# A change to a kernel

A Trainium2 kernel in raw Bass. Each change is traced through the code before it is run; then its result is given, and at the end why.

## The inputs

From the reference program:

~~~python
D_MODEL = 1024
BATCH = 1
SEQ = 256
DEPTH = 2
DEC_BATCH = 1
DEC_SEQ = 64
PAST_LEN = 512
CHUNK = 64
N_EVEN = (DEPTH + 1) // 2
N_ODD = DEPTH // 2
EPS = 1e-6
A_HEADS = 8
A_HEAD_DIM = 64
A_W = A_HEADS * A_HEAD_DIM
IDX_HEADS = 4
IDX_DIM = 64
TOPK_MAX = 256
Q_BLOCK = 64
N_BUCKETS = 32
MAX_DISTANCE = 128
B_HEADS = 4
B_KEY_DIM = 64
B_VAL_DIM = 128
B_KW = B_HEADS * B_KEY_DIM
B_VW = B_HEADS * B_VAL_DIM
B_GATE_RANK = 16
B_GATE_TAU = 16.0
C_HEADS = 8
C_HEAD_DIM = 128
C_W = C_HEADS * C_HEAD_DIM
CONV_WIDTH = 4
CONV_CH = 3 * C_W
D_FF = 2816
EVEN_SIZES = (A_W, A_W, A_W, IDX_HEADS * IDX_DIM, IDX_DIM, IDX_HEADS, B_KW, B_KW, B_VW, B_VW, B_GATE_RANK)
EVEN_IN = 3 * A_W + IDX_HEADS * IDX_DIM + IDX_DIM + IDX_HEADS + 2 * B_KW + 2 * B_VW + B_GATE_RANK
ODD_SIZES = (CONV_CH, C_W, C_HEADS, C_HEADS)
ODD_IN = CONV_CH + C_W + 2 * C_HEADS
kernel_name = 'streaming_dsa_gla_gdn_macaron_step'
~~~

The reference program's inputs, by name, type and shape:

~~~text
x_prompt: float32 [1, 256, 1024]
x_sample: float32 [1, 64, 1024]
cache_attn_k: float32 [1, 1, 512, 8, 64]
cache_attn_v: float32 [1, 1, 512, 8, 64]
cache_idx_k: float32 [1, 1, 512, 64]
state_gla: float32 [1, 1, 4, 64, 128]
state_delta: float32 [1, 1, 8, 128, 128]
state_conv: float32 [1, 1, 3, 3072]
ffn_norm: float32 [2, 2, 1024]
ffn_w_gate: float32 [2, 2, 1024, 2816]
ffn_w_up: float32 [2, 2, 1024, 2816]
ffn_w_down: float32 [2, 2, 2816, 1024]
mix_norm: float32 [2, 1024]
ev_w_in: float32 [1, 1024, 3412]
ev_q_norm: float32 [1, 64]
ev_k_norm: float32 [1, 64]
rel_bias: float32 [32, 8]
ev_gate_w2: float32 [1, 16, 256]
ev_gate_b2: float32 [1, 256]
ev_gla_norm: float32 [1, 128]
ev_w_out: float32 [1, 1024, 1024]
od_w_in: float32 [1, 1024, 4112]
od_conv_w: float32 [1, 4, 3072]
od_a_log: float32 [1, 8]
od_dt_bias: float32 [1, 8]
od_norm: float32 [1, 128]
od_w_out: float32 [1, 1024, 1024]
~~~

## The kernel

This version passes the check below. Parts that the changes do not touch are left out, as marked.

~~~python
from contextlib import ExitStack
import concourse.bass as bass
from concourse import mybir
ALU = mybir.AluOpType
ACT = mybir.ActivationFunctionType
F32 = mybir.dt.float32
F32R = mybir.dt.float32r
AX = mybir.AxisListType.X
P = 128
D = 1024
KT = D // P
TP, TS = 256, 64
T = TP + TS
ARENA_N = 53080
RB_N = 29408
CH = 64
NCH = T // CH
PAST = 512
FF = 2816
FT = FF // P
# ... lines 21 to 31 left out
C_H, C_D, C_PAIRS = 8, 128, 4
# ... lines 33 to 47 left out
OD_TILES = [t for a in (8, 10, 12, 14, 0, 2, 4, 6, 16, 18, 20, 22, 24, 26, 28, 30) for t in (a, a + 1)]
N_OD = len(OD_TILES)
N_CONV = 24
GU_FFN = [0, 22 + 14, 22 + 14 + 22, 22 + 14 + 22 + 22 + 16]
GU_EV = 22
GU_OD = 80
DN_FFN = [0, 12, 20, 32]
DN_EV, DN_OD = 8, 28
CHUNK_ORDER = (0, 4, 1, 2, 3)
# ... lines 57 to 74 left out
def build(nc, I, O):
    with ExitStack() as ctx:
        def sb(name, shape):
            return ctx.enter_context(nc.sbuf_tensor(name, shape, F32))
        def sem(name):
            return ctx.enter_context(nc.semaphore(name))
        PS = ctx.enter_context(nc.psum_tensor("PS", [P, 8 * 512], F32))
# ... lines 82 to 92 left out
        def rounded(name, at, *dims):
            return nc.alloc_sbuf_tensor_at(name, [P, *dims], F32R, offset=arena_at + 4 * at)
# ... lines 95 to 97 left out
        dn, dn_at = place("dn", 2, FT * 128)
        RA, RA_at = place("RA", 7040)
        RB, RB_at = place("RB", RB_N)
        ident, _ = place("ident", P)
        ones, _ = place("ones", P)
        cols, _ = place("cols", 226)
        rs, _ = place("rs", 1280)
        oT = hT[:, :, :]
# ... lines 106 to 111 left out
        def bank(b, n=512, at=0):
            return PS[:, b * 512 + at:b * 512 + at + n]
        def banks(b, m, n):
            return PS[:, b * 512:(b + m) * 512].rearrange("p (a c) -> p a c", a=m)[:, :, 0:n]
        HALO = 4
        def padded(b):
            return PS[:, b * 512:b * 512 + NCH * (CH + HALO)].rearrange("p (c w) -> p c w", w=CH + HALO)
        def view(t, at, *dims):
            n = 1
            for d in dims:
                n *= d
            flat = t[:, at:at + n]
            if len(dims) == 1:
                return flat
            names = "abcd"[:len(dims)]
            return flat.rearrange(f"p ({' '.join(names)}) -> p {' '.join(names)}",
                                  **{n_: d for n_, d in zip(names, dims)})
# ... lines 129 to 167 left out
        bd_at = n
# ... lines 169 to 192 left out
        gdm = view(RB, l_at + 640, B_PAIRS, T)
        gdl = view(RB, l_at + 1280, B_PAIRS, T)
# ... lines 195 to 201 stand in the diff
        lev = view(RB, n, 6, P); n += 768
        maskI = view(RB, n, P); n += P
        rows8 = view(RB, n, 4, T); n += 4 * T
        gl = view(RB, n, C_H, NCH); n += C_H * NCH
        es8 = view(RB, n, C_H, NCH); n += C_H * NCH
        colG = view(RB, n, 2, NCH, C_PAIRS); n += 40
        egc = view(RB, n, NCH, C_PAIRS); n += 20
        ncol = view(RB, n, NCH, C_PAIRS); n += 20
        kcol = view(RB, n, NCH, C_PAIRS); n += 20
        vcol = view(RB, n, NCH, C_PAIRS); n += 20
        klc = view(RB, n, NCH, C_PAIRS); n += 20
        hcol = view(RB, n, 4, 10); n += 40
# ... lines 214 to 242 stand in the diff
        gated = view(rs, 640, 2, T)
        def group(g):
            return (kv, qv)[g // 2][:, 2 * (g % 2):2 * (g % 2) + 2, :, :].rearrange("p a c e -> p (a c e)")
# ... lines 246 to 249 left out
        def Sg(i):
# ... lines 251 to 260 stand in the diff
            return (S_odd, Sd[:, 0, :, :], S_odd, Sd[:, 0, :, :], S_sample)[c]
# ... lines 262 to 271 left out
        C_FFN, C_MIX, C_GLA, C_OD, C_B2, C_QN, C_KN = 0, 32, 48, 49, 50, 52, 53
        C_CONV, C_ST = 54, 150
# ... lines 274 to 276 left out
        gu_half, gu_done = sem("gu_half"), sem("gu_done")
        dn_half, dn_done = sem("dn_half"), sem("dn_done")
        x_upd = sem("x_upd")
        scaled, tanh_done, act_mid, act_done, act_split = (sem(s) for s in (
# ... lines 281 to 286 left out
        params_in, x_in, caches_in, small_in, out_sem = (sem(s) for s in (
            "params_in", "x_in", "caches_in", "small_in", "out_sem"))
        pool_step, dve_step, act_step = sem("pool_step"), sem("dve_step"), sem("act_step")
        wo_hi, wo_lo, o_hi, o_lo = sem("wo_hi"), sem("wo_lo"), sem("o_hi"), sem("o_lo")
# ... lines 291 to 344 left out
        names = ("ev_evac kct_pe kct_evac kw_pe kw_evac idx_prep raw raw_used comb comb_used qk_read gspread "
                 "gnormed dwi_ready hsq hsum qk_rstd q_ready k_ready gate_pe gate_used g_neg g_ln g_args "
                 "g_exps bds_ready zero ktr ktok_evac vtr vtok_evac ga_pe abd_ready vp_pe vk_evac kl_pe "
# ... lines 348 to 357 stand in the diff
        def _(sp):
# ... lines 359 to 431 left out
        def _(pe):
# ... lines 433 to 491 left out
            def project_out(base_dn, base_x, wo, lo_before, out_hi, out_lo, first):
                for m in range(KT):
# ... lines 494 to 497 left out
                    out = bank(4 + m % 2, T)
# ... lines 499 to 505 stand in the diff
                            pe.wait_ge(o_lo, 3)
                        mm(out, w_hi, out_hi[:, k, :], start=(i == 0), stop=False)
                        mm(out, w_hi, out_lo[:, k, :], start=False, stop=False)
# ... lines 509 to 514 left out
            def project_odd(t):
# ... lines 516 to 521 left out
                for k in range(KT):
# ... lines 523 to 526 left out
                    w_hi, w_lo = (w_mix[:, j, part, k * P:(k + 1) * P] for part in range(2))
# ... lines 528 to 533 left out
            def project_in(n, t, h_lo_, evac):
                for j in range(2):
                    if t + j >= 4:
                        pe.wait_ge(evac, t + j - 3)
                    for k in range(KT):
# ... lines 539 to 542 left out
                        w_hi, w_lo = (w_mix[:, j, part, k * P:(k + 1) * P] for part in range(2))
# ... lines 544 to 700 left out
                def turn(b):
                    if b == 0:
                        pe.wait_ge(s["gnormed"], 1)
                    pe.wait_ge(s["p_ready"], b + 1)
                    if b in (2, 3):
                        pe.wait_ge(s["pt_evac"], b)
                    nk = CH * (b + 1)
                    for kt, bk in enumerate(PTB[b]):
                        w = min(P, nk - kt * P)
                        for p in range(A_PAIRS):
                            ins = tr(bank(bk)[0:w, p * P:(p + 1) * P], logit(b)[:, p, kt * P:kt * P + w], ident[:, :])
                    ins.then_inc(s["pt_pe"], 1)
# ... lines 713 to 779 left out
            def odd():
                gates()
                for t in range(N_OD):
# ... lines 783 to 804 left out
                    if t in (17, 18):
# ... lines 806 to 811 stand in the diff
                    if t == 30:
                        value_rows(2)
                    if t >= N_CONV:
# ... lines 815 to 819 left out
                    if t == 31:
# ... lines 821 to 827 stand in the diff
                for k in range(KT):
                    pe.wait_ge(x_upd, X_OD - KT + k + 3)
                    ins = mm(bank(4, T)[0:40, :], wab[:, k, :], xT[:, k, :], start=(k == 0), stop=(k == KT - 1))
                ins.then_inc(o["ab_pe"], 1)
            def gate_columns():
                pe.wait_ge(o["g_rows"], 1)
                for w in range(2):
                    for c in range(NCH):
                        at = (w * NCH + c) * 8
# ... lines 837 to 903 left out
            def inverse_tu(m):
# ... lines 905 to 922 left out
                ins.then_inc(o["u_pe"], 1)
            def value_rows(c):
                if c == 0:
                    pe.wait_ge(o["silu"], N_CONV)
                if c == 2:
                    pe.wait_ge(o["kk_used"], 2 * NCH)
                if c >= 3:
                    pe.wait_ge(o["vt_evac"], c - 2)
# ... lines 931 to 1004 stand in the diff
                    rows = P if i < 2 else TS
# ... lines 1006 to 1019 left out
        def _(sc):
            act_ = sc.activation
            steps = [0]
            def link(ins):
                steps[0] += 1
                ins.then_inc(act_step, 1)
                sc.wait_ge(act_step, steps[0])
            def copy(out, in_, scale=1.0):
                return act_(out, in_, ACT.Copy, scale=scale)
            def prologue():
                rows = [(0, 32, 0, I["ffn_norm"].rearrange("a b (k p) -> (a b k) p", p=P)),
# ... lines 1031 to 1094 left out
            def split_mix(n, t, halves=(0, 1)):
                j = t % 2
                sc.wait_ge(gu_loaded[n % 2], 32 * (n // 2 + 1))
                if t < 2:
                    sc.wait_ge(lo_done, halves_before(1 if n < GU_OD else 3, 0))
                raw = gu[:, n % 2, :].rearrange("p (k c) -> p k c", k=KT)[:, :, j * P:(j + 1) * P]
                for half in halves:
                    if t >= 2 and half == 0:
                        sc.wait_ge(mix_half, t - 1 + (0 if n < GU_OD else N_EV))
                    elif t >= 2:
                        sc.wait_ge((gu_half, gu_done)[j], n)
                    copy(w_mix[:, j, 0, half * 512:(half + 1) * 512].rearrange("p (k c) -> p k c", k=4),
                         raw[:, 4 * half:4 * half + 4, :]).then_inc(mix_hi, 1)
# ... lines 1108 to 1147 left out
            def split_out(base_dn, m, wo):
                n = base_dn + m
                sc.wait_ge(dn_loaded[n % 2], 16 * (n // 2 + 1))
                if m >= 2:
# ... lines 1152 to 1158 stand in the diff
                for p in range(A_PAIRS):
                    sc.wait_ge(s["kct_pe"], p + 1)
                    copy(kcT[:, p, :], bank(p)).then_inc(s["kct_evac"], 1)
                sc.wait_ge(s["kct_pe"], 5)
                copy(kiT[0:IDX_D, TP:TP + PAST], bank(7)[0:IDX_D, :])
                copy(kiT[IDX_D:P, TP:TP + PAST], bank(7)[0:IDX_D, :]).then_inc(s["kct_evac"], 1)
# ... lines 1165 to 1280 left out
            def odd():
# ... lines 1282 to 1311 left out
                def decay(c):
                    link(act_(Dm[:, c, :, :], Dm[:, c, :, :], ACT.Abs))
                    act_(Dm[:, c, :, :], Dm[:, c, :, :], ACT.Exp, scale=-1.0).then_inc(o["dexp"], 1)
# ... lines 1315 to 1324 left out
                def first_u(c):
                    sc.wait_ge(o["u1_pe"], c + 1)
                    copy(uT[:, c, :, :], bank(7 if c < 2 else 5).rearrange("p (a c) -> p a c", a=4)).then_inc(o["u1_evac"], 1)
                def y_out(m):
                    sc.wait_ge(o["y_pe"], m + 1)
                    if m >= 2:
                        sc.wait_ge(o["u_pe"], m - 1)
                    copy(yT[:, m % 2, :, :], bank(4).rearrange("p (a c) -> p a c", a=4)).then_inc(o["y_evac"], 1)
                def value_out(c):
                    if c == 0:
                        sc.wait_ge(o["bm"], 25)
                    sc.wait_ge(o["vt_pe"], c + 1)
# ... lines 1337 to 1342 stand in the diff
                    if 1 <= t <= N_CONV:
                        silu_tanh(t - 1)
                    if t + 2 < N_OD:
# ... lines 1346 to 1364 left out
                    if t == 11:
                        sc.wait_ge(o["recip"], 2)
                        act_(hcol[:, 0:2, :], hcol[:, 0:2, :], ACT.Sqrt).then_inc(o["rstd"], 1)
                    if 12 <= t < 17:
                        first_u(t - 12)
                    if 13 <= t < N_CONV:
                        y_out(t - 13)
                    if t == 13:
# ... lines 1373 to 1378 stand in the diff
                    if t == 30:
                        value_out(2)
                    if t >= N_CONV:
                        for m in (11 + 2 * (t - N_CONV), 12 + 2 * (t - N_CONV)):
                            if m < 25:
                                y_out(m)
# ... lines 1385 to 1427 stand in the diff
                    for half in range(2):
                        sc.wait_ge(pro_pe, 7 + 2 * i + half + 1)
                        copy(ytok[0:n_, i, half * 512:(half + 1) * 512], bank(2 * i + half)[0:n_, :])\
# ... lines 1431 to 1450 left out
        def _(ve):
            tt, ts, stt, cp = ve.tensor_tensor, ve.tensor_scalar, ve.scalar_tensor_tensor, ve.tensor_copy
            steps = [0]
            def link(ins):
                steps[0] += 1
                ins.then_inc(dve_step, 1)
                ve.wait_ge(dve_step, steps[0])
# ... lines 1458 to 1543 left out
            def open_odd():
                ve.memset(PS[:, 0:2048].rearrange("p (b w) -> p b w", w=512)[:, :, 1:HALO], 0.0)
                ve.wait_ge(small_in, 96)
                tt(wab, wab, cols[:, C_MIX + 8:C_MIX + 16].unsqueeze(2).to_broadcast([P, KT, 40]), ALU.mult)\
                    .then_inc(o["odd_open"], 1)
            def split_out(base_dn, m, wo, before):
                for half in range(2):
# ... lines 1551 to 1557 stand in the diff
                    if m in (2, 4):
                        split_out(base_dn, m // 2 + 1, wo, before)
                    if m == 6:
                        split(1 if base_dn == DN_EV else 3, gu, 0, 0, 0)
                    ve.wait_ge((dn_half, dn_done)[m % 2], half_count(base_dn, m))
                    tt(xT[:, m, :], bank(4 + m % 2, T), xT[:, m, :], ALU.add).then_inc(x_upd, 1)
# ... lines 1564 to 1777 left out
            def odd():
                g = [growv(i)[0:C_H, :] for i in range(4)]
                def by_pair(col):
                    return col.rearrange("p c (g a) -> p c g a", g=2)
                def sums_by_pair(first):
                    return hcol[:, first:first + 2, :].rearrange("p g (a c) -> p c g a", a=2)
                def scale(t):
                    ve.wait_ge((gu_half, gu_done)[t % 2], GU_OD + t // 2 + 1)
                    raw = padded(odd_bank(t))[:, :, HALO:]
                    by_token = rstd.rearrange("p (c t) -> p c t", t=CH)
                    if t < N_CONV:
                        tt(raw, raw, by_token, ALU.mult).then_inc(o["scaled"], 1)
                    else:
                        if t == N_CONV:
                            ve.wait_ge(o["qe"], NCH)
                        tt(zT[:, t - N_CONV, :].rearrange("p (c t) -> p c t", t=CH), raw, by_token, ALU.mult)\
                            .then_inc(o["z_evac"], 1)
                def conv(t):
                    tile_ = OD_TILES[t]
# ... lines 1797 to 1803 stand in the diff
                        if back < 3:
                            link(ins)
                    ins.then_inc(o["conv"], 1)
                def silu(t):
                    ve.wait_ge(o["th"], t + 1)
# ... lines 1809 to 1814 stand in the diff
                    tt(g[3], bank(4, T)[32:32 + C_H, :], rstd[32:32 + C_H, :], ALU.mult).then_inc(s["g_neg"], 1)
                def gate_sums():
                    ve.wait_ge(s["g_ln"], 2)
                    ve.wait_ge(o["masks"], 1)
# ... lines 1819 to 1821 left out
                    ts(g[3], g[3], 0.5, 0.5, ALU.mult, ALU.add).then_inc(o["g_rows"], 1)
# ... lines 1823 to 1844 left out
                def head_sum(g_):
                    ve.wait_ge(o["sum"], g_ + 1)
                    at = bank(7 if g_ < 2 else 5)[:, 10 * g_:10 * g_ + 10]
# ... lines 1848 to 1893 left out
                for t in range(N_OD):
# ... lines 1895 to 1915 left out
                    if 14 <= t < N_CONV:
                        update(t - 14)
                    if t in (17, 18):
# ... lines 1919 to 1977 stand in the diff
            ve.sem_inc(act_split, 2)
# ... lines 1979 to 1986 left out
        def _(po):
            steps = [0]
            def link(ins):
                steps[0] += 1
                ins.then_inc(pool_step, 1)
                po.wait_ge(pool_step, steps[0])
            def store(dst, src):
                po.dma_start(dst, src).then_inc(out_sem, 16)
# ... lines 1995 to 2036 left out
            def split_mix(n, t):
                j = t % 2
                raw = gu[:, n % 2, :].rearrange("p (k c) -> p k c", k=KT)[:, :, j * P:(j + 1) * P]
                for half in range(2):
                    w = slice(half * 512, (half + 1) * 512)
                    po.wait_ge(mix_hi, mix_halves(n) + 2 * j + half + 1)
                    po.tensor_tensor(w_mix[:, j, 1, w].rearrange("p (k c) -> p k c", k=4),
                                     raw[:, 4 * half:4 * half + 4, :],
                                     w_mix[:, j, 0, w].bitcast(F32).rearrange("p (k c) -> p k c", k=4),
                                     ALU.subtract).then_inc(mix_lo, 1)
            def split_out(base_dn, m, wo, before):
# ... lines 2048 to 2054 stand in the diff
                split_mix(GU_EV + t // 2, t)
                if t == 1:
                    po.memset(view(RA, 2560, 1280), 0.0).then_inc(s["zero"], 1)
                    po.memset(view(RA, 0, 2560), 0.0).then_inc(s["zero"], 1)
# ... lines 2059 to 2062 left out
            po.wait_ge(gu_done, GU_EV + len(EV_LOADS))
# ... lines 2064 to 2071 left out
            split_out(DN_EV, 0, ev_wo, 0)
            squares_of(NORM_FFN[1], X_FFN[1])
            po.wait_ge(x_upd, X_FFN[1] + 2)
# ... lines 2075 to 2081 stand in the diff
            for par in range(2):
                h = slice(par * CH, (par + 1) * CH)
# ... lines 2084 to 2086 left out
            for i in range(6):
                m = 1 << i
                part = lev[:, i, :].rearrange("p (n r) -> p n r", r=2 * m)[:, :, 0:m]
# ... lines 2090 to 2092 left out
                ins = sel(out=part, in_=part, compare_op=ALU.is_ge, fill=0.0, base=2 * m - 1,
                          pattern=[[2 * m, P // (2 * m)], [0, m]], channel_multiplier=-1)
                if i < 5:
# ... lines 2096 to 2101 stand in the diff
            def level_mask(m):
                c = m % NCH
# ... lines 2104 to 2110 stand in the diff
                    po.wait_ge(o["dexp"], c + 2)
                    masked(At[:, c, :, :], Dm[:, c, :, :], maskI.unsqueeze(1), o["am"])
# ... lines 2113 to 2119 left out
                    level_mask(t - 12)
                if t >= N_CONV:
# ... lines 2122 to 2137 stand in the diff
            store(O["y_sample"][0], ytok[0:TS, 2, :])
            po.wait_ge(out_sem, 16 * 14)
# ... lines 2140 to 2154 left out
    ins = {name: nc.dram_tensor(f"in_{name}", arrays[f"in_{name}"].shape, F32, kind="ExternalInput").ap()
           for name in INPUTS}
# ... lines 2157 to 2160 left out
~~~

## The check

Each version is built for the chip and then run in the instruction-level simulator with its race detector on. The run must end, and the outputs must be finite and agree with the reference within bounds. A version can fail by a data race, a semaphore race, a deadlock, NaN or inf, wrong values, a read of memory that it has not written, or a refusal by the build. The simulator fills memory that was never written with NaN and refuses most reads of bytes that still belong to an earlier tile.

## Change 1, to the kernel above

~~~diff
--- before.py
+++ after.py
@@ -195,7 +195,7 @@
         vp = pr[:, T_V:T_V + 4, :].rearrange("p a b -> p (a b)").rearrange("p (u e) -> p u e", e=P)
         n = high_at
         Sd = view(RB, n, 2, C_H, P); n += 2048
-        cst = view(RB, n, 24, 6); n += 144
+        cst = view(RB, n, 2, 3, 24); n += 144
         dm_at = n
         wab = view(RB, n, KT, 40)
         Dm = view(RB, n, NCH, C_PAIRS, P); n += 2560
@@ -214,29 +214,31 @@
         ocol = view(RB, n, NCH, 4); n += 20
         assert n <= RB_N, n
         n = 0
-        vnew = view(RB, n, C_PAIRS, 2, P)
-        Rr = view(RB, n + 1024, C_PAIRS, P)
-        S_sample = view(RB, n + 1536, C_H, P)
+        vnew = view(RB, n, C_PAIRS, P)
+        Rr = view(RB, n + 512, C_PAIRS, P)
+        S_sample = view(RB, n + 1024, C_H, P)
+        squared = view(RB, n + 2048, 2, P)
         n += KT * T
+        zT = view(RB, n, 8, T)
+        expG = view(RB, n, 8, T)
+        od_o_hi = rounded("od_o_hi", RB_at + n, KT, T); n += 8 * T
+        vv = view(RB, n, C_PAIRS, NCH, P); n += 2560
         kv = view(RB, n, C_PAIRS, NCH, P); n += 2560
-        vv = view(RB, n, C_PAIRS, NCH, P); n += 2560
-        zT = view(RB, n, 8, T)
-        expG = view(RB, n, 8, T); n += 8 * T
         uT = view(RB, n, NCH, C_PAIRS, P); n += 2560
         At = view(RB, n, NCH, C_PAIRS, P); n += 2560
-        Kl = view(RB, n, NCH, C_PAIRS, P)
-        csr = view(RB, n, 24 * P); n += 2560
+        Kl = view(RB, n, NCH, C_PAIRS, P); n += 2560
         Lm = view(RB, n, NCH, C_PAIRS, P); n += 2560
         Vb = Lm
+        csr = view(RB, n, 2, P); n += 2 * P
         assert n <= SPLIT_N, n
         qv = view(RA, 4480, C_PAIRS, NCH, P)
         tT = view(RA, 1280, NCH, C_PAIRS, P)
         cring = view(RA, 0, 4, T)
         S_odd = view(RA, 0, C_H, P)
-        sqO = view(RA, 1024, 512)
-        zth = view(RA, 1920, 8, T)
+        unit = view(RA, 1024, C_PAIRS, P)
         yT = dn[:, 1, 1280:2304].rearrange("p (s a c) -> p s a c", s=2, a=C_PAIRS)
         sq4 = view(rs, 0, 4 * T)
+        S_decayed = view(rs, 0, C_H, P)
         vbx = pr[:, T_VB:T_VB + 4, :].rearrange("p a b -> p (a b)").rearrange("p (a c e) -> p a c e", a=2, e=P)
         ytok = view(RA, 0, 3, D)
         tanh_g = view(rs, 0, 2, T)
@@ -251,10 +253,11 @@
             return Sg5 if i == 5 else Sgs[:, i if i < 5 else 5, :, :]
         ev_o_hi = rounded("ev_o_hi", RB_at, KT, T)
         ev_o_lo = rounded("ev_o_lo", RB_at + T_QB * T, KT, T)
-        ev_wo = (rounded("ev_wo0", RB_at + bd_at + 320, 2, 2048), rounded("ev_wo1", RA_at, 2, 2048))
-        od_o_hi = rounded("od_o_hi", RA_at + 1920, KT, T)
+        ev_wo = tuple((rounded(f"ev_wo_hi{i}", at, 2048), rounded(f"ev_wo_lo{i}", at + 2048, 2048))
+                      for i, at in enumerate((RB_at + bd_at + 320, RA_at)))
         od_o_lo = rounded("od_o_lo", hT_at, KT, T)
-        od_wo = (rounded("od_wo0", RB_at + 5120, 2, 2048), rounded("od_wo1", RB_at + dm_at, 2, 2048))
+        od_wo = ((rounded("od_wo_hi0", RB_at + 5120, 2048), rounded("od_wo_lo0", RA_at + 1920, 2048)),
+                 (rounded("od_wo_hi1", RB_at + dm_at, 2048), rounded("od_wo_lo1", RB_at + dm_at + 2048, 2048)))
         def state_before(c):
             return (Sd[:, 0, :, :], S_odd, Sd[:, 0, :, :], S_odd, Sd[:, 1, :, :])[c]
         def state_after(c):
@@ -348,10 +351,10 @@
                  "su_pe sg_ready go_pe go_evac gsq gsum grecip grstd sil_t ob_ready qk_pe l_done nmx exps_done "
                  "p_ready pt_pe pt_evac pv_pe pv_evac bias_out bias_in")
         s = {k: sem("ev_" + k) for k in names.split()}
-        names = ("scaled tap z_evac odd_open ab_pe conv th silu zero_v masks g_rows col_pe cols_ready row_pe row_used dexp "
+        names = ("scaled tap z_evac odd_open ab_pe conv th silu masks g_rows col_pe cols_ready row_pe row_used dexp "
                  "sq sum recip rstd am lev0 kk_pe kk_used kt_evac vt_pe vt_evac t1 u1_pe u1_evac bm y_pe y_evac "
-                 "t_pe u_pe t_upd u_upd cs_pe cs_evac eg qe ks_pe r_ready vn_pe vn_evac o_pe s_pe s_upd osq osum "
-                 "orecip orstd osp zt og")
+                 "t_pe u_pe t_upd u_upd cs_pe cs_evac eg qe ks_pe r_ready vn_pe vn_evac o_pe s_pe s_upd osum "
+                 "orecip o_evac decayed turned zt og")
         o = {k: sem("od_" + k) for k in names.split()}
         block = ctx.enter_context(nc.Block())
         @block.sync
@@ -499,7 +502,7 @@
                     for i in range(KT):
                         k = (first + i) % KT
                         at = k * 256 + (m % 2) * P
-                        w_hi, w_lo = (wo[m // 2 % 2][:, part, at:at + P] for part in range(2))
+                        w_hi, w_lo = (wo[m // 2 % 2][part][:, at:at + P] for part in range(2))
                         if m == 0 and base_dn == DN_EV and i == 0:
                             pe.wait_ge(o_lo, 1)
                         if m == 0 and base_dn == DN_EV and i == 4:
@@ -806,6 +809,8 @@
                         head_sums_odd(t - 15)
                     if 19 <= t < N_CONV:
                         query_products(t - 19)
+                    if t == 26:
+                        conv_states()
                     if t == 29:
                         value_rows(0)
                         value_rows(1)
@@ -821,7 +826,7 @@
                         value_rows(3)
                         value_rows(4)
                 recurrence()
-                pe.wait_ge(o_lo, 3 + NCH)
+                pe.wait_ge(o_lo, 3 + 2 * NCH)
                 project_out(DN_OD, X_OD, od_wo, 8, od_o_hi, od_o_lo, 0)
             def gates():
                 pe.wait_ge(o["odd_open"], 1)
@@ -931,74 +936,94 @@
                 for p in range(C_PAIRS):
                     ins = tr(bank(value_bank(c))[:, p * P:(p + 1) * P], vv[:, p, c, :], ident[:, :])
                 ins.then_inc(o["vt_pe"], 1)
-            def out_sums(n_):
-                pe.wait_ge(o["osq"], n_ + 1)
-                for p in range(C_PAIRS):
-                    ins = mm(bank(7)[:, 4 * n_ + p:4 * n_ + p + 1], sqO[:, p * P:(p + 1) * P], ones[:, 0:1],
-                             start=True, stop=True)
-                ins.then_inc(o["osum"], 1)
-            def out_rstd(n_):
-                pe.wait_ge(o["orstd"], n_ + 1)
-                if n_:
-                    pe.wait_ge(o["og"], n_)
-                for p in range(C_PAIRS):
-                    ins = mm(bank(5)[:, p * P:(p + 1) * P], ocol[:, n_, p:p + 1].to_broadcast([P, P]), ident[:, :],
-                             start=True, stop=True)
-                ins.then_inc(o["osp"], 1)
+            def conv_states():
+                pe.wait_ge(o["silu"], N_CONV)
+                for a in range(2):
+                    ins = tr(bank(3)[0:72, a * P:(a + 1) * P], cst[:, a, :, :].rearrange("p j t -> p (j t)"), ident[:, :])
+                ins.then_inc(o["cs_pe"], 1)
             def recurrence():
                 pe.wait_ge(o["u_upd"], 5 * NCH)
                 pe.wait_ge(o["vt_evac"], NCH)
                 pe.wait_ge(o["qe"], NCH)
                 pe.wait_ge(o["z_evac"], 8)
-                pe.wait_ge(o["zero_v"], 1)
                 pe.wait_ge(caches_in, 16 * 6)
-                for n_, c in enumerate(CHUNK_ORDER):
-                    S = state_before(c)
-                    if n_:
-                        pe.wait_ge(o["r_ready"], n_)
-                    if n_ > 1:
-                        pe.wait_ge(o["s_upd"], n_ if n_ > 2 else 1)
-                    for p in range(C_PAIRS):
+                def state_ready(n_, h):
+                    if n_ == 2:
+                        pe.wait_ge(o["s_upd"], 1 + h)
+                    elif n_ > 2:
+                        pe.wait_ge(o["s_upd"], 2 * n_ - 1 + h)
+                def state_times_key(n_, h):
+                    c = CHUNK_ORDER[n_]
+                    state_ready(n_, h)
+                    pe.wait_ge(o["vn_evac"], 2 * n_ - 1 + h)
+                    for pp in range(2):
+                        p = 2 * h + pp
                         for par in range(2):
-                            ins = mm(bank(0)[par * CH:(par + 1) * CH, p * P:(p + 1) * P],
-                                     kv[:, p, c, par * CH:(par + 1) * CH], S[:, 2 * p + par, :],
+                            ins = mm(bank(h)[par * CH:(par + 1) * CH, pp * P:(pp + 1) * P],
+                                     kv[:, p, c, par * CH:(par + 1) * CH], state_before(c)[:, 2 * p + par, :],
                                      start=True, stop=True)
                     ins.then_inc(o["ks_pe"], 1)
+                def new_values(n_, h):
+                    c = CHUNK_ORDER[n_]
                     if n_:
-                        out_sums(n_ - 1)
-                    pe.wait_ge(o["r_ready"], n_ + 1)
-                    for p in range(C_PAIRS):
-                        ins = mm(bank(1)[:, p * P:(p + 1) * P], uT[:, c, p, :], Rr[:, p, :], start=True, stop=True)
+                        pe.wait_ge(o["r_ready"], 2 * n_ - 1 + h)
+                    for pp in range(2):
+                        p = 2 * h + pp
+                        ins = mm(bank(h)[:, 256 + pp * P:256 + (pp + 1) * P], uT[:, c, p, :],
+                                 Rr[:, p, :] if n_ else Vb[:, c, p, :], start=True, stop=True)
                     ins.then_inc(o["vn_pe"], 1)
-                    pe.wait_ge(o["vn_evac"], n_ + 1)
+                def state_change(n_, h):
+                    c = CHUNK_ORDER[n_]
+                    pe.wait_ge(o["vn_evac"], 2 * n_ + h + 1)
+                    if n_ + h:
+                        pe.wait_ge(o["s_upd"], 2 * n_ + h)
+                    for pp in range(2):
+                        p = 2 * h + pp
+                        for par in range(2):
+                            rows = slice(par * CH, (par + 1) * CH)
+                            ins = mm(bank(2 + par)[:, p * P:(p + 1) * P], Kl[rows, c, p, :],
+                                     vnew[rows, p, :], start=True, stop=True)
+                    ins.then_inc(o["s_pe"], 1)
+                def outputs(n_, h):
+                    c = CHUNK_ORDER[n_]
+                    pe.wait_ge(o["vn_evac"], 2 * n_ + h + 1)
                     if n_:
-                        pe.wait_ge(o["s_upd"], n_)
-                    for p in range(C_PAIRS):
-                        ins = mm(bank(3 + p // 2)[:, (p % 2) * 256:(p % 2) * 256 + 256], Kl[:, c, p, :],
-                                 vnew[:, p, :, :], start=True, stop=True)
-                    ins.then_inc(o["s_pe"], 1)
+                        state_ready(n_, h)
+                        pe.wait_ge(o["o_evac"], 2 * n_ - 1 + h)
+                    for pp in range(2):
+                        p = 2 * h + pp
+                        out = bank(4 + h)[:, pp * P:(pp + 1) * P]
+                        if n_:
+                            for par in range(2):
+                                mm(out[par * CH:(par + 1) * CH, :], qv[:, p, c, par * CH:(par + 1) * CH],
+                                   state_before(c)[:, 2 * p + par, :], start=True, stop=False)
+                        ins = mm(out, At[:, c, p, :], vnew[:, p, :], start=(n_ == 0), stop=True)
+                    ins.then_inc(o["o_pe"], 1)
+                def turn(n_, h):
+                    pe.wait_ge(o["o_evac"], 2 * n_ + h + 1)
                     if n_:
-                        out_rstd(n_ - 1)
+                        pe.wait_ge(o["og"], 2 * n_ - 1 + h)
+                    for pp in range(2):
+                        ins = tr(bank(6 + h)[:, pp * P:(pp + 1) * P], unit[:, 2 * h + pp, :], ident[:, :])
+                    ins.then_inc(o["turned"], 1)
+                for n_ in range(NCH):
                     if n_:
-                        pe.wait_ge(o["osq"], n_)
-                    for p in range(C_PAIRS):
-                        for par in range(2):
-                            out = bank(2)[:, p * P + par * CH:p * P + (par + 1) * CH]
-                            mm(out, S[:, 2 * p + par, :], qv[:, p, c, par * CH:(par + 1) * CH],
-                               start=True, stop=False)
-                            ins = mm(out, vnew[:, p, par, :], At[:, c, p, par * CH:(par + 1) * CH],
-                                     start=False, stop=True)
-                    ins.then_inc(o["o_pe"], 1)
-                out_sums(NCH - 1)
-                for t in range(24):
-                    if t == 0:
-                        pe.wait_ge(o["s_upd"], NCH)
-                    b, at = (t // 4, t % 4) if t < 16 else (6 + (t - 16) // 4, t % 4)
-                    if t == 20:
-                        pe.wait_ge(o["orecip"], NCH)
-                    ins = tr(bank(b)[0:6, at * P:(at + 1) * P], cst[:, t, :], ident[:, :])
-                ins.then_inc(o["cs_pe"], 1)
-                out_rstd(NCH - 1)
+                        state_times_key(n_, 0)
+                        state_change(n_ - 1, 1)
+                        outputs(n_ - 1, 1)
+                        turn(n_ - 1, 0)
+                    new_values(n_, 0)
+                    if n_:
+                        state_times_key(n_, 1)
+                    state_change(n_, 0)
+                    outputs(n_, 0)
+                    if n_:
+                        turn(n_ - 1, 1)
+                    new_values(n_, 1)
+                outputs(NCH - 1, 1)
+                state_change(NCH - 1, 1)
+                turn(NCH - 1, 0)
+                turn(NCH - 1, 1)
             def epilogue():
                 pe.wait_ge(x_upd, X_FFN[3] + 2 + KT)
                 for i in range(3):
@@ -1152,7 +1177,7 @@
                     sc.wait_ge(dn_done, n - 1)
                 for half in range(2):
                     w = slice(half * 1024, (half + 1) * 1024)
-                    copy(wo[m % 2][:, 0, w], dn[:, n % 2, w]).then_inc(wo_hi, 1)
+                    copy(wo[m % 2][0][:, w], dn[:, n % 2, w]).then_inc(wo_hi, 1)
             def even():
                 split_mix(GU_EV, 0)
                 split_mix(GU_EV, 1)
@@ -1337,6 +1362,12 @@
                     for p in range(C_PAIRS):
                         ins = copy(Vb[:, c, p, :], bank(value_bank(c))[:, p * P:(p + 1) * P], vcol[:, c, p:p + 1])
                     ins.then_inc(o["vt_evac"], 1)
+                def gate_tanh(t):
+                    i = t - N_CONV
+                    sc.wait_ge(o["z_evac"], i + 1)
+                    if i >= 4:
+                        sc.wait_ge(o["zt"], 2 * i - 7)
+                    act_(cring[:, i % 4, :], zT[:, i, :], ACT.Tanh, scale=0.5).then_inc(o["zt"], 1)
                 for t in range(N_OD):
                     if t + 2 < N_OD:
                         split_mix(GU_OD + t // 2 + 1, t + 2, (0,))
@@ -1373,6 +1404,11 @@
                         square(2)
                     if t == 17:
                         square(3)
+                    if N_CONV < t:
+                        gate_tanh(t - 1)
+                    if t == 26:
+                        sc.wait_ge(o["cs_pe"], 1)
+                        copy(csr[0:72, :, :], bank(3)[0:72, 0:256].rearrange("p (a c) -> p a c", a=2)).then_inc(o["cs_evac"], 1)
                     if t == 29:
                         value_out(0)
                         value_out(1)
@@ -1385,43 +1421,51 @@
                     if t == 31:
                         value_out(3)
                         value_out(4)
-                sc.wait_ge(o["u_pe"], 5 * NCH)
-                sc.wait_ge(o["z_evac"], 8)
-                act_(zth, zT, ACT.Tanh, scale=0.5).then_inc(o["zt"], 1)
-                def root_out(n_):
-                    sc.wait_ge(o["orecip"], n_ + 1)
-                    act_(ocol[:, n_, :], ocol[:, n_, :], ACT.Sqrt).then_inc(o["orstd"], 1)
-                def out_high(n_):
+                gate_tanh(31)
+                def value_rows_out(n_, h):
+                    sc.wait_ge(o["vn_pe"], 2 * n_ + h + 1)
+                    if n_:
+                        sc.wait_ge(o["o_pe"], 2 * n_ - 1 + h)
+                    copy(vnew[:, 2 * h:2 * h + 2, :], bank(h)[:, 256:512].rearrange("p (a e) -> p a e", a=2))\
+                        .then_inc(o["vn_evac"], 1)
+                def output_squares(n_, h):
+                    sc.wait_ge(o["o_pe"], 2 * n_ + h + 1)
+                    for pp in range(2):
+                        p = 2 * h + pp
+                        ins = act_(squared[:, pp, :], bank(4 + h)[:, pp * P:(pp + 1) * P], ACT.Square, accum_out=ocol[:, n_, p:p + 1])
+                    ins.then_inc(o["osum"], 1)
+                def output_unit(n_, h):
+                    sc.wait_ge(o["orecip"], 2 * n_ + h + 1)
+                    if n_:
+                        sc.wait_ge(o["turned"], 2 * n_ - 1 + h)
+                    link(act_(ocol[:, n_, 2 * h:2 * h + 2], ocol[:, n_, 2 * h:2 * h + 2], ACT.Sqrt, scale=0.25))
+                    for pp in range(2):
+                        p = 2 * h + pp
+                        ins = copy(unit[:, p, :], bank(4 + h)[:, pp * P:(pp + 1) * P], ocol[:, n_, p:p + 1])
+                    ins.then_inc(o["o_evac"], 1)
+                def output_high(n_, h):
                     w = slice(CHUNK_ORDER[n_] * CH, (CHUNK_ORDER[n_] + 1) * CH)
-                    sc.wait_ge(o["og"], n_ + 1)
-                    copy(od_o_hi[:, :, w], oT[:, :, w]).then_inc(o_hi, 1)
-                for n_, c in enumerate(CHUNK_ORDER):
-                    sc.wait_ge(o["vn_pe"], n_ + 1)
+                    sc.wait_ge(o["og"], 2 * n_ + h + 1)
+                    copy(od_o_hi[:, 4 * h:4 * h + 4, w], oT[:, 4 * h:4 * h + 4, w]).then_inc(o_hi, 1)
+                for n_ in range(NCH):
+                    value_rows_out(n_, 0)
                     if n_:
-                        sc.wait_ge(o["o_pe"], n_)
-                    for par in range(2):
-                        h = slice(par * CH, (par + 1) * CH)
-                        ins = copy(vnew[h, :, par, :], bank(1)[h, :].rearrange("p (a e) -> p a e", a=4))
-                    ins.then_inc(o["vn_evac"], 1)
+                        output_squares(n_ - 1, 1)
+                        output_unit(n_ - 1, 1)
+                    output_squares(n_, 0)
+                    value_rows_out(n_, 1)
+                    output_unit(n_, 0)
                     if n_:
-                        root_out(n_ - 1)
-                        sc.wait_ge(o["osum"], n_)
-                    sc.wait_ge(o["o_pe"], n_ + 1)
-                    copy(oT[:, :, c * CH:(c + 1) * CH], bank(2).rearrange("p (h t) -> p h t", t=CH))
-                    act_(sqO, bank(2), ACT.Square).then_inc(o["osq"], 1)
-                    if n_ > 1:
-                        out_high(n_ - 2)
+                        output_high(n_ - 1, 0)
+                        output_high(n_ - 1, 1)
+                    if n_ == 1:
+                        split_out(DN_OD, 0, od_wo)
                     if n_ == 2:
-                        sc.wait_ge(o["zt"], 2)
-                        split_out(DN_OD, 0, od_wo)
-                    if n_ == 3:
                         split_out(DN_OD, 1, od_wo)
-                out_high(NCH - 2)
-                root_out(NCH - 1)
-                sc.wait_ge(o["cs_pe"], 1)
-                copy(csr[0:6, 0:2048], PS[0:6, 0:2048])
-                copy(csr[0:6, 2048:3072], PS[0:6, 3072:4096]).then_inc(o["cs_evac"], 1)
-                out_high(NCH - 1)
+                output_squares(NCH - 1, 1)
+                output_unit(NCH - 1, 1)
+                output_high(NCH - 1, 0)
+                output_high(NCH - 1, 1)
             def epilogue():
                 for i in range(3):
                     n_ = P if i < 2 else TS
@@ -1551,7 +1595,7 @@
                     w = slice(half * 1024, (half + 1) * 1024)
                     ve.wait_ge(wo_lo, before + 2 * m + half)
                     ve.wait_ge(wo_hi, before + 2 * m + half + 1)
-                    tt(wo[m % 2][:, 1, w], dn[:, (base_dn + m) % 2, w], wo[m % 2][:, 0, w].bitcast(F32), ALU.subtract)\
+                    tt(wo[m % 2][1][:, w], dn[:, (base_dn + m) % 2, w], wo[m % 2][0][:, w].bitcast(F32), ALU.subtract)\
                         .then_inc(wo_lo, 1)
             def residual(base_dn, wo, before):
                 for m in range(KT):
@@ -1797,7 +1841,7 @@
                     raw = padded(odd_bank(t))
                     c_ = cring[:, t % 4, :].rearrange("p (c t) -> p c t", t=CH)
                     ve.wait_ge(o["tap"], t + 1)
-                    cp(cst[:, tile_, :].rearrange("p (a j) -> p a j", a=2), raw[:, 3:5, CH + 1:CH + HALO])
+                    cp(cst[:, :, :, tile_], raw[:, 3:5, CH + 1:CH + HALO])
                     for back in range(1, 4):
                         at = C_CONV + 24 * (3 - back) + tile_
                         ins = stt(c_, raw[:, :, HALO - back:HALO - back + CH], cols[:, at:at + 1], c_, ALU.mult, ALU.add)
@@ -1809,6 +1853,10 @@
                     h = t % 8
                     stt((kv, qv, vv)[t // 8][:, h // 2, :, (h % 2) * CH:(h % 2 + 1) * CH], padded(odd_bank(t))[:, :, HALO:], 1.0,
                         cring[:, t % 4, :].rearrange("p (c t) -> p c t", t=CH), ALU.add, ALU.mult).then_inc(o["silu"], 1)
+                def gate_silu(t):
+                    i = t - N_CONV
+                    ve.wait_ge(o["zt"], 2 * i + 1)
+                    stt(zT[:, i, :], cring[:, i % 4, :], 1.0, zT[:, i, :], ALU.add, ALU.mult).then_inc(o["zt"], 1)
                 def gates_scaled():
                     ve.wait_ge(o["ab_pe"], 1)
                     tt(g[0], bank(4, T)[0:C_H, :], rstd[0:C_H, :], ALU.mult)
@@ -1919,59 +1967,76 @@
                         head_sum(t - 15)
                     if 19 <= t < N_CONV:
                         queries(t - 19)
+                    if t > N_CONV:
+                        gate_silu(t - 1)
                     if t >= N_CONV:
                         for m in (10 + 2 * (t - N_CONV), 11 + 2 * (t - N_CONV)):
                             if m < 25:
                                 update(m)
-                def out_norm(n_):
-                    ve.wait_ge(o["osum"], n_ + 1)
+                gate_silu(31)
+                def right_side(n_, h):
                     c = CHUNK_ORDER[n_]
-                    link(stt(ocol[:, n_, :].rearrange("p (g a) -> p g a", g=2),
-                             bank(7)[:, 4 * n_:4 * n_ + 4].rearrange("p (g a) -> p g a", g=2), 1.0 / C_D,
-                             sums_by_pair(2)[:, c, :, :], ALU.mult, ALU.add))
-                    ve.reciprocal(ocol[:, n_, :], ocol[:, n_, :]).then_inc(o["orecip"], 1)
-                def out_gate(n_):
-                    w = slice(CHUNK_ORDER[n_] * CH, (CHUNK_ORDER[n_] + 1) * CH)
-                    ve.wait_ge(o["osp"], n_ + 1)
-                    link(stt(oT[:, :, w], oT[:, :, w], cols[:, C_OD:C_OD + 1],
-                             bank(5).rearrange("p (h t) -> p h t", t=CH), ALU.mult, ALU.mult))
-                    stt(oT[:, :, w], oT[:, :, w], 0.5, zth[:, :, w], ALU.mult, ALU.mult).then_inc(o["og"], 1)
-                def out_low(n_):
-                    w = slice(CHUNK_ORDER[n_] * CH, (CHUNK_ORDER[n_] + 1) * CH)
-                    ve.wait_ge(o_hi, 3 + n_ + 1)
-                    tt(od_o_lo[:, :, w], oT[:, :, w], od_o_hi[:, :, w].bitcast(F32), ALU.subtract).then_inc(o_lo, 1)
-                ve.wait_ge(o["zero_v"], 1)
-                for n_, c in enumerate(CHUNK_ORDER):
-                    ve.wait_ge(o["ks_pe"], n_ + 1)
-                    ve.wait_ge(o["vt_evac"], NCH)
-                    if n_:
-                        ve.wait_ge(o["vn_pe"], n_)
-                    for p in range(C_PAIRS):
-                        ins = stt(Rr[:, p, :], bank(0)[:, p * P:(p + 1) * P], ncol[:, c, p:p + 1], Vb[:, c, p, :],
+                    ve.wait_ge(o["ks_pe"], 2 * n_ - 1 + h)
+                    for pp in range(2):
+                        p = 2 * h + pp
+                        ins = stt(Rr[:, p, :], bank(h)[:, pp * P:(pp + 1) * P], ncol[:, c, p:p + 1], Vb[:, c, p, :],
                                   ALU.mult, ALU.add)
                     ins.then_inc(o["r_ready"], 1)
+                def state_next(n_, h):
+                    c = CHUNK_ORDER[n_]
+                    heads = slice(4 * h, 4 * h + 4)
+                    ve.wait_ge(o["s_pe"], 2 * n_ + h + 1)
+                    change = banks(2, 2, 512)[:, :, 256 * h:256 * (h + 1)].rearrange("p par (a e) -> p a par e", a=2)
+                    def by_pair(state):
+                        return state[:, heads, :].rearrange("p (a par) e -> p a par e", a=2)
                     if n_:
-                        out_norm(n_ - 1)
-                    ve.wait_ge(o["s_pe"], n_ + 1)
+                        ve.wait_ge(o["decayed"], 2 * n_ - 1 + h)
+                        ins = tt(by_pair(state_after(c)), by_pair(S_decayed), change, ALU.add)
+                    else:
+                        ins = cp(by_pair(state_after(c)), change)
+                    ins.then_inc(o["s_upd"], 1)
+                def output_norm(n_, h):
+                    c = CHUNK_ORDER[n_]
+                    pairs = slice(2 * h, 2 * h + 2)
+                    ve.wait_ge(o["osum"], 2 * n_ + h + 1)
+                    link(stt(ocol[:, n_, pairs], ocol[:, n_, pairs], 1.0 / C_D, sums_by_pair(2)[:, c, h, :], ALU.mult, ALU.add))
+                    ve.reciprocal(ocol[:, n_, pairs], ocol[:, n_, pairs]).then_inc(o["orecip"], 1)
+                def output_gate(n_, h):
+                    w = slice(CHUNK_ORDER[n_] * CH, (CHUNK_ORDER[n_] + 1) * CH)
+                    heads = slice(4 * h, 4 * h + 4)
+                    ve.wait_ge(o["turned"], 2 * n_ + h + 1)
+                    stt(oT[:, heads, w], bank(6 + h)[:, 0:256].rearrange("p (a t) -> p a t", a=4), cols[:, C_OD:C_OD + 1],
+                        zT[:, heads, w], ALU.mult, ALU.mult).then_inc(o["og"], 1)
+                def output_low(n_, h):
+                    w = slice(CHUNK_ORDER[n_] * CH, (CHUNK_ORDER[n_] + 1) * CH)
+                    heads = slice(4 * h, 4 * h + 4)
+                    ve.wait_ge(o_hi, 3 + 2 * n_ + h + 1)
+                    tt(od_o_lo[:, heads, w], oT[:, heads, w], od_o_hi[:, heads, w].bitcast(F32), ALU.subtract)\
+                        .then_inc(o_lo, 1)
+                ve.wait_ge(o["vt_evac"], NCH)
+                ve.wait_ge(o["zt"], 16)
+                for n_ in range(NCH):
+                    if n_:
+                        right_side(n_, 0)
+                        state_next(n_ - 1, 1)
+                        right_side(n_, 1)
+                        output_norm(n_ - 1, 1)
+                        output_gate(n_ - 1, 0)
+                    state_next(n_, 0)
+                    output_norm(n_, 0)
+                    if n_:
+                        output_gate(n_ - 1, 1)
                     if n_ > 1:
-                        ve.wait_ge(o["s_upd"], n_)
-                    for h in range(C_H):
-                        ins = stt(state_after(c)[:, h, :], state_before(c)[:, h, :], es8[:, h, c:c + 1],
-                                  bank(3 + h // 4)[:, (h % 4) * P:(h % 4 + 1) * P], ALU.mult, ALU.add)
-                    ins.then_inc(o["s_upd"], 1)
-                    if n_ == 0:
-                        ve.wait_ge(o["zt"], 1)
-                        stt(zth, zth, 1.0, zT, ALU.add, ALU.mult).then_inc(o["zt"], 1)
-                        ve.wait_ge(o["zt"], 2)
-                    else:
-                        out_gate(n_ - 1)
-                    if n_ > 2:
-                        out_low(n_ - 3)
-                out_norm(NCH - 1)
-                out_low(NCH - 3)
-                out_low(NCH - 2)
-                out_gate(NCH - 1)
-                out_low(NCH - 1)
+                        output_low(n_ - 2, 0)
+                        output_low(n_ - 2, 1)
+                state_next(NCH - 1, 1)
+                output_norm(NCH - 1, 1)
+                output_low(NCH - 2, 0)
+                output_low(NCH - 2, 1)
+                output_gate(NCH - 1, 0)
+                output_gate(NCH - 1, 1)
+                output_low(NCH - 1, 0)
+                output_low(NCH - 1, 1)
                 residual(DN_OD, od_wo, 8)
             ve.sem_inc(x_upd, 2)
             ve.sem_inc(act_done, 2)
@@ -2048,7 +2113,7 @@
                 for half in range(2):
                     w = slice(half * 1024, (half + 1) * 1024)
                     po.wait_ge(wo_hi, before + 2 * m + half + 1)
-                    po.tensor_tensor(wo[m % 2][:, 1, w], dn[:, (base_dn + m) % 2, w], wo[m % 2][:, 0, w].bitcast(F32),
+                    po.tensor_tensor(wo[m % 2][1][:, w], dn[:, (base_dn + m) % 2, w], wo[m % 2][0][:, w].bitcast(F32),
                                      ALU.subtract).then_inc(wo_lo, 1)
             squares_of(NORM_EV, X_EV)
             for t in range(N_EV):
@@ -2075,7 +2140,6 @@
             po.wait_ge(out_sem, 16 * 8)
             po.memset(lev, 0.0)
             po.memset(maskI, 0.0)
-            po.memset(Sd[:, 0, :, :], 0.0)
             po.memset(growv(1), 1.0)
             link(po.memset(klc, 0.0))
             po.memset(growv(1).rearrange("p (c t) -> p c t", t=CH)[:, :, 0:1], 0.0)
@@ -2096,6 +2160,8 @@
                     link(ins)
             ins.then_inc(o["masks"], 1)
             squares_of(NORM_FFN[2], X_FFN[2])
+            split_mix(GU_OD, 0)
+            split_mix(GU_OD, 1)
             squares_of(NORM_OD, X_OD)
             def masked(dst, src, mask, done):
                 po.tensor_tensor(dst, src, mask.to_broadcast([P, C_PAIRS, P]), ALU.mult).then_inc(done, 1)
@@ -2104,7 +2170,7 @@
                 if m >= NCH:
                     po.wait_ge(o["y_pe"], m - NCH + 1)
                 masked(Dm[:, c, :, :], Lm[:, c, :, :], lev[:, m // NCH + 1:m // NCH + 2, :], o["bm"])
-            for t in range(N_OD):
+            for t in range(2, N_OD):
                 split_mix(GU_OD + t // 2, t)
                 if 11 <= t < 16:
                     c = t - 11
@@ -2122,16 +2188,29 @@
                     for m in (12 + 2 * (t - N_CONV), 13 + 2 * (t - N_CONV)):
                         if m < 25:
                             level_mask(m)
-            po.wait_ge(gu_done, GU_OD + 16)
-            po.memset(vnew.rearrange("p a b e -> p (a b e)"), 0.0).then_inc(o["zero_v"], 1)
-            for m in range(2):
-                split_out(DN_OD, m, od_wo, 8)
-            po.wait_ge(o["s_upd"], NCH)
+            po.wait_ge(o["cs_evac"], 1)
+            for a, name in enumerate(("p_conv", "s_conv")):
+                store(O[name][0, 0].rearrange("j (t d) -> (j t) d", d=P), csr[0:72, a, :])
+            def decay(n_, h):
+                c = CHUNK_ORDER[n_]
+                heads = slice(4 * h, 4 * h + 4)
+                if n_ == 1:
+                    po.wait_ge(caches_in, 16 * 6)
+                    po.wait_ge(o["sum"], 4)
+                else:
+                    po.wait_ge(o["s_upd"], 2 * n_ - 1 + h)
+                po.tensor_tensor(S_decayed[:, heads, :], state_before(c)[:, heads, :],
+                                 es8[:, heads, c:c + 1].to_broadcast([P, 4, P]), ALU.mult).then_inc(o["decayed"], 1)
+            for n_ in range(1, NCH):
+                decay(n_, 0)
+                decay(n_, 1)
+                if n_ == 2:
+                    split_out(DN_OD, 0, od_wo, 8)
+                if n_ == 3:
+                    split_out(DN_OD, 1, od_wo, 8)
+            po.wait_ge(o["s_upd"], 2 * NCH)
             store(O["p_delta"][0, 0].rearrange("h d e -> d h e"), Sd[:, 0, :, :])
             store(O["s_delta"][0, 0].rearrange("h d e -> d h e"), S_sample)
-            po.wait_ge(o["cs_evac"], 1)
-            store(O["p_conv"][0, 0], csr[0:3, :])
-            store(O["s_conv"][0, 0], csr[3:6, :])
             squares_of(NORM_FFN[3], X_FFN[3])
             po.wait_ge(pro_evac, 13)
             store(O["y_prompt"][0].rearrange("(i p) d -> p i d", p=P), ytok[:, 0:2, :])
~~~

### Trace

1. Hunks in order.
- Layout: `cst` becomes [2,3,24]. `vnew` and `Rr` shrink. New names are `squared`, `unit`, `S_decayed`. `zT` and `od_o_hi` now share bytes. `csr` moves to its own 256 words. `od_wo` is split into hi and lo pieces.
- Semaphores: `zero_v`, `osq`, `orstd`, `osp` go; `o_evac`, `decayed`, `turned` come.
- PE: `conv_states` at t=26, and a recurrence in halves over banks 0 to 7.
- ACT: `gate_tanh`, `csr` copy at t=26, new output functions.
- DVE: `gate_silu`, `right_side`, `state_next`, `output_*`.
- Pool: the `Sd` memset goes, two `split_mix` calls move earlier, conv stores move, `decay` is new.

2. Addresses. KT*T = 2560. `zT`/`od_o_hi` take 2560..5120, `vv` 5120..7680, `kv` ..10240, `uT` ..12800, `At` ..15360, `Kl` ..17920, `Lm` ..20480, `csr` ..20736. The old sum was 20480. `SPLIT_N` is in lines left out, so the assert cannot be evaluated. Low region: `vnew` 0..512, `Rr` ..1024, `S_sample` 1024..2048, `squared` 2048..2304, below 2560. RA: `S_odd` 0..1024, `unit` 1024..1536, `tT` 1280..3840, `od_wo_lo0` 1920..3968, `qv` from 4480. `od_wo_hi0` 5120..7168 lies in `vv`, whose last readers precede `vt_evac`.

3. Does `od_o_hi` destroy `zT` before it is read? Both are [8,T] at one offset. `output_high(n,h)` writes the same heads and window that `output_gate(n,h)` read, after `sc.wait_ge(o["og"], 2 * n_ + h + 1)`. Closed.

4. `zt` is raised by two engines. DVE `gate_silu(i)` waits 2i+1. ACT tanh(i) needs `z_evac` i+1. If, as the loop shape suggests, `scale(24+i)` sits in DVE trip 24+i, it follows `gate_silu` of index i-2, issued in trip 23+i. So 2i+1 needs tanh(0..i) and silu(0..i-1), and tanh(i+1) cannot come before silu(i-1). The set behind each odd level is fixed, although tanh(i) and silu(i-1) may arrive in either order. That is the oddest point for a semaphore detector.

5. Does `sc.wait_ge(o["zt"], 2 * i - 7)` protect the `cring` slot? For i=4 it asks for 1, which tanh(0) alone meets; silu(0) is not implied. But tanh(4) also waits `z_evac` 5, from `scale(28)`, issued on in-order DVE after `gate_silu(24)` of trip 25. The weak wait is covered by `z_evac`, subject to the unseen call of `scale`.

6. `conv_states`: `silu` 24 orders every `cst` copy before the transposes. Output [72,128] per a has row j*24+tile, and the store groups `(j t)` with d=128: 3 rows of 3072. Chunks 3 and 4 are prompt and sample. Bank 3 could be wanted by a later projection while ACT copies. `odd_bank` and lines 815 to 819 are left out. ACT issues the copy in trip 26 before `y_out(15)`, and DVE `update(15)` in trip 26 needs the PE result built on that `y_evac`. If PE does m=15 in trip 26, its trip 27 is behind the copy. This remains partly unseen.

7. n=0. The zero state is skipped: `new_values(0,h)` uses `Vb`, guarded by `vt_evac`; `outputs(0,h)` uses start=True; `state_next(0,h)` copies. Nothing reads `Sd[:, 0]` before `state_next(2,h)` writes it, so the dropped memset leaves no reader. The dropped zeroing of `vnew` needs `At` zero off its diagonal blocks. `maskI` is zeroed and filled per `par`, lines partly left out. The state change takes only `rows` of `Kl` and `vnew`, so it needs no padding.

8. State hazards. Order of chunks is 0,4,1,2,3. At n=2, `state_ready` asks `s_upd` 1+h, the writes of `S_odd`. At n=3 it asks 5+h, the writes of `Sd[:,0]` at n=2. `state_next(3,0)` overwrites `S_odd` after `s_pe` 7; PE issued `outputs(2,1)` before `state_change(3,0)`, and matmuls complete in order. `state_next(4,0)` overwrites `Sd[:,0]` after `outputs(3,1)` likewise. Pool `decay(2,h)` waits 3+h, which is `state_next(1,h)`, the last reader of that half of `S_decayed`. `decay(1,h)` waits `sum` 4, freeing `sq4`.

9. Banks. `state_times_key(1,0)` waits `vn_evac` 1, so ACT has left bank 0. `new_values(n,h)` waits `r_ready` 2n-1+h, so DVE has left bank h. Banks 2 and 3 are rewritten only after `s_upd` 2n+h. Different row tiles use different banks, `bank(2 + par)`, as the Trainium skill's page "PSUM — Partial Sum Buffer" demands. Banks 4 and 5 wait `o_evac`; banks 6 and 7 wait `og`. In `outputs` the two 64-row start=True matmuls clear quadrants 0,1 and 2,3; the full-height one then adds; the second pair opens only after the first is complete.

10. `Rr` and `vnew` reuse. `right_side(n,h)` waits `ks_pe`, issued after `new_values(n-1,h)`. `value_rows_out(n,1)` waits `o_pe` 2n, and `state_change(n-1,1)` precedes that output. `unit` half h is rewritten after `turned` 2n-1+h.

11. Deadlock, trip 2. PE: key(2,0) needs `vn_evac` 3, from ACT in trip 1. change(1,1) needs `vn_evac` 4 and `s_upd` 3. outputs(1,1) needs `o_evac` 2. turn(1,0) needs `o_evac` 3 and `og` 1. DVE gives `og` 1 in its trip 1 on `turned` 1, from PE's trip 1. new_values(2,0) needs `r_ready` 3, on `ks_pe` 3. ACT then squares (1,1), DVE norms, ACT gives `o_evac` 4, and turn(1,1) asks `og` 2. No cycle. Tail: outputs(4,1), change(4,1), then turns on `o_evac` 9 and 10; `o_lo` reaches 3+10, which PE awaits.

12. Values. `Sqrt` with scale=0.25 on the reciprocal gives half the rstd, replacing the old 0.5. `gate_silu` gives (tanh+1)*z. The transpose of `unit` puts columns as pair, par, token, read as a=4 heads. The `change` view maps bank to par and column to pair. `link` separates the root from its use as scale.

13. Pool stores still number 14 in all. Moving `split_mix` 0 and 1 before `squares_of(NORM_OD, X_OD)` would hang only if ACT's split waited on those squares; its printed waits are `gu_loaded` and `lo_done`. Where ACT calls it is left out.

14. Weighing. No printed line yields a certain fault. The riskiest new access is the `cring` and `zt` ring, closed by `z_evac` and in-order DVE; next are bank 3 at t=26 and the unordered `zt` increments. The forecast is that it passes, with a semaphore or data race as the main alternative.

Verdict before the run: it passes the check (chance of passing: 66 in 100).

### Result

The version passed the check.

## Why change 1 passed

A near version failed with a data race:

~~~text
RaceCondition: Single-core race (core 0)
WRITE(RB_54) without proper synchronization with prior op READ(RB_54) which is PE instruction #7310, but this WRITE is only synchronized with PE instructions through #7307.
Prior Instruction I-5192 :  PE Matmult out=[dt.float32@PS_set+2560:[[4096, 128], [1, 128]]] in=[dt.float32@RB_54_set+256:[[29408, 128], [1, 128]], dt.float32@RB_54_set+14592:[[29408, 128], [1, 128]]] start_tensor_calc=False stop_tensor_calc=True tile_size=(128, 128) tile_position=(0, 0) 
[cut]
~~~

From that version to this one:

~~~diff
--- before.py
+++ after.py
@@ -987,4 +987,5 @@
                 def outputs(n_, h):
                     c = CHUNK_ORDER[n_]
+                    pe.wait_ge(o["vn_evac"], 2 * n_ + h + 1)
                     if n_:
                         state_ready(n_, h)
~~~

The place most easily broken is the PE tail. In every other call, `state_change(n_, h)` is issued before `outputs(n_, h)` and already waits for ACT's copy into `vnew`. The tail reverses them: `outputs(NCH - 1, 1)` comes before `state_change(NCH - 1, 1)`. There only the wait inside `outputs`, `pe.wait_ge(o["vn_evac"], 2 * n_ + h + 1)`, here 10, puts the read of `vnew` after its write.

The near version lacks exactly that line. Its message names a PE matmul with output at PS+2560, which is bank 5. Its inputs are RB+256, `vnew` pair 2, and RB+14592. With `At` at 12800, the remainder 1792 is 3*512+256: chunk 3, pair 2. That is `outputs(4, 1)`, first pair.

The WRITE is not named. It is likely ACT's `copy(vnew[:, 2 * h:2 * h + 2, :], ...)` in `value_rows_out(4, 1)`. That copy waits for `vn_pe` 10 and `o_pe` 8, and neither covers this matmul. PE's `state_ready` and `o_evac` 8 do not wait for the copy either.

The deciding rule, from the message, is that a write and an earlier read of the same bytes need synchronization. With the line present, PE waits for the copy, which fills `vnew` before the read.

On a chip. No chip run of this version is shown, and a pass in the simulator leaves that open.

The trace in hindsight. The forecast was right, but the trace never named the line that carries the result. Step 11 lists the tail as "outputs(4,1), change(4,1)" without asking what puts ACT's `vnew` copy before the first of them. Step 10 covers reuse of `vnew` only, from the earlier half's reads to the next write.

Step 1 is false in "`vnew` and `Rr` shrink". `Rr` stays `C_PAIRS, P`, 512 words, and only moves from n + 1024 to n + 512; `vnew` alone shrinks, 1024 to 512.

The pass settles, for the simulator, the `SPLIT_N` assert, bank 3 at t=26, the `zt` levels and the unseen mask lines. Steps 2, 4, 5, 6, 7 and 13 rested partly on left-out lines or the guessed place of `scale`.

To carry over. When a software-pipelined loop is split into halves, compare the call order in the tail with that in the body. A wait that repeats a neighbour's in the body may be the only guard where the tail swaps the two calls.
